# A change to a kernel

A Trainium2 kernel in raw Bass. Each change is traced through the code before it is run; then its result is given, and at the end why.

## The inputs

From the reference program:

~~~python
D_MODEL = 1024
BATCH = 1
SEQ = 256
DEPTH = 1
DEC_BATCH = 8
DEC_SEQ = 4
PAST_LEN = 2048
PAGE_SIZE = 128
LRU_WIDTH = D_MODEL
LRU_HEADS = 16
LRU_HEAD_DIM = LRU_WIDTH // LRU_HEADS
CONV_WIDTH = 4
LRU_C = 8.0
POOL_WIDTH = D_MODEL
POOL_WINDOWS = (2, 4, 8, 16)
POOL_GROUPS = len(POOL_WINDOWS)
POOL_GROUP_DIM = POOL_WIDTH // POOL_GROUPS
POOL_BUF = max(POOL_WINDOWS) - 1
N_EXPERTS = 32
TOP_K = 4
D_EXPERT = D_MODEL
SWIGLU_LIMIT = 7.0
SWIGLU_ALPHA = 1.702
PLE_DIM = 256
EPS = 1e-6
IN_COLS = LRU_WIDTH + POOL_WIDTH + 2 * D_MODEL
kernel_name = "hybrid_rglru_pool_moe_decode_step"
~~~

The reference program's inputs, by name, type and shape:

~~~text
x_prompt: float32 [1, 256, 1024]
x_sample: float32 [8, 4, 1024]
p_prompt: float32 [1, 1, 256, 256]
p_sample: float32 [1, 8, 4, 256]
state_lru_h: float32 [1, 8, 1024]
state_conv: float32 [1, 8, 3, 1024]
state_pool: float32 [1, 8, 15, 1024]
g_mix: float32 [1, 1024]
w_in: float32 [1, 1024, 4096]
conv_w: float32 [1, 4, 1024]
conv_b: float32 [1, 1024]
w_rg_a: float32 [1, 16, 64, 64]
b_rg_a: float32 [1, 1024]
w_rg_x: float32 [1, 16, 64, 64]
b_rg_x: float32 [1, 1024]
lru_lambda: float32 [1, 1024]
pool_w: float32 [1, 4, 256, 256]
pool_scale: float32 [1, 1024]
w_proj_a: float32 [1, 1024, 1024]
w_proj_b: float32 [1, 1024, 1024]
w_out: float32 [1, 1024, 1024]
g_moe: float32 [1, 1024]
w_router: float32 [1, 1024, 32]
b_router: float32 [1, 32]
w_gate_up: float32 [1, 32, 1024, 2048]
b_gate_up: float32 [1, 32, 2048]
w_down: float32 [1, 32, 1024, 1024]
b_down: float32 [1, 32, 1024]
g_ple: float32 [1, 1024]
w_ple_gate: float32 [1, 1024, 1024]
w_ple: float32 [1, 256, 1024]
g_ple_post: float32 [1, 1024]
g_final: float32 [1024]
~~~

## The kernel

This version passes the check below. Parts that the changes do not touch are left out, as marked.

~~~python
from contextlib import ExitStack
import concourse.bass as bass
from concourse import mybir
ALU = mybir.AluOpType
ACT = mybir.ActivationFunctionType
AX = mybir.AxisListType
F32 = mybir.dt.float32
BF16 = mybir.dt.bfloat16
I32 = mybir.dt.int32
U32 = mybir.dt.uint32
P = 128
D = 1024
KC = D // P
SEQ = 256
DB, DS = 8, 4
NTOK = SEQ + DB * DS
TT = 3
# ... lines 18 to 26 left out
NE = 32
TOPK = 4
CAP = 64
PASSES = -(-NTOK // CAP)
NCH = NE * PASSES
# ... lines 32 to 40 left out
CHUNK_BANK = {"gate": 0, "hT": 0, "up": 1, "out": 2}
B_S, B_Y = 3, [4, 5, 6, 7, 3]
B_X = [6, 7]
FIRST_INPUTS = [(("xg", "ahead"), B_X[0]), (("xg", 0), B_X[1]), (("xg", 2), B_X[0]), (("xg", 4), B_X[1])]
# ... lines 45 to 50 stand in the diff
GU_PIECES, PIECES = KC // 2, KC // 2 + 2
QUAD_PIECES = 4 * PIECES
BIAS_PARTS = 3
BIAS_ROWS = BIAS_PARTS * NE
# ... lines 55 to 71 left out
def plan_psum():
    turns, uses = {}, [0] * 8
    ring, at = [0, 1, 2, 7], [0]
    def take(name, bank=None):
# ... lines 76 to 86 left out
    at[0] = 1
# ... lines 88 to 110 left out
    late = [("state", i, h) for i in (2, 0, 1) for h in range(2)] + [("pT", t) for t in range(TT)] \
        + [("ple", t, h) for t in range(TT) for h in range(2)]
    late_uses = [0] * 8
    for i, name in enumerate(late):
        bank = 4 + i % 4
        turns[name] = (bank, uses[bank] + 2 * LATE_QUAD * (2 if bank in B_X else 1) + late_uses[bank])
        late_uses[bank] += 1
    return turns, uses, late_uses
# ... lines 119 to 129 left out
def hybrid_layer(nc, x_prompt, x_sample, p_prompt, p_sample, state_lru_h, state_conv, state_pool,
# ... lines 131 to 135 left out
    turns, bank_uses, late_uses = plan_psum()
    ctx = ExitStack()
    with ctx:
        def sb(name, shape, dt=F32):
            return ctx.enter_context(nc.sbuf_tensor(name, shape, dt))
# ... lines 141 to 143 left out
        ring = sb("ring", [P, SLOTS, KC, 512])
        x_tok = sb("x_tok", [P, TT, D])
        u_tok = sb("u_tok", [P, TT, D])
        work = sb("work", [P, 5, KC * NTOK])
        uT, ya, yb, ga, gb = (work[:, i, :].rearrange("p (c t) -> p c t", c=KC) for i in range(5))
        ident = sb("ident", [P, P])
        before = sb("before", [P, P], BF16)
        ones = sb("ones", [P, P], BF16)
        iota_cap = sb("iota_cap", [P, CAP])
        iota_pass = sb("iota_pass", [P, PASSES])
# ... lines 154 to 160 left out
        wrouter = sb("wrouter", [P, KC, NE])
        brouter = sb("brouter", [P, NE])
        vec = sb("vec", [P, NVEC])
        gain_pairs = sb("gain_pairs", [P, KC])
        lam = carve(12 * KC).rearrange("p (i c) -> p i c", i=12)
        expert_col = sb("expert_col", [P, NE + 1], BF16)
# ... lines 167 to 169 left out
        tails = sb("tails", [P, 2, KC, TAIL])
# ... lines 171 to 174 left out
        stat = sb("stat", [P, 5, 4, TT])
        root_spare = sb("root_spare", [P, TT])
        sig_spare = sb("sig_spare", [P, TT])
        logits = sb("logits", [P, TT, NE])
        top = sb("top", [P, TT, 8])
        topi = sb("topi", [P, TT, 8], U32)
        topf = sb("topf", [P, TT, 8])
        wts = sb("wts", [P, TT, 8])
        chosen = sb("chosen", [P, TT, NE])
        member = sb("member", [P, TT, NE], BF16)
# ... lines 185 to 191 stand in the diff
        flat_x = x_tok[:].rearrange("p t d -> p (t d)")
        xc, r_, i_, a_ = (flat_u[:, k * 2 * XC_W:(k + 1) * 2 * XC_W].rearrange("p (c w) -> p c w", c=2)
                          for k in range(4))
        xb, s1, s2 = (flat_x[:, k * 2 * XB_W:(k + 1) * 2 * XB_W].rearrange("p (c w) -> p c w", c=2)
# ... lines 196 to 204 left out
        xg = flat_w[:, 0:2 * KC * CAP].rearrange("p (i c s) -> p c i s", i=2, c=KC)
# ... lines 206 to 208 left out
        hT = sg.rearrange("p (c s) -> p c s", s=CAP)
# ... lines 210 to 215 left out
        below = sb("below", [P, PASSES])
        iota_slot = sb("iota_slot", [P, CAP])
# ... lines 218 to 226 left out
        sel = [flat_w[:, at:at + 2 * CAP] for at in (4 * W + 2 * D, 4 * W + 2 * D + 2 * CAP, 2 * D)]
# ... lines 228 to 235 left out
        filled = [sem(f"psum_filled{b}") for b in range(8)]
        emptied = [sem(f"psum_emptied{b}") for b in range(8)]
# ... lines 238 to 268 left out
        pick_gu_ready = sem("pick_gu_ready")
        pick_d_ready = sem("pick_d_ready")
# ... lines 271 to 311 left out
        def place(Q, i, q):
            at = PIECES * i + q
            if isinstance(Q, int) and Q == 0 and at < SLOTS:
                return at, 0
            return (at - 1) % SLOTS, Q * (QUAD_PIECES // SLOTS) + (at - 1) // SLOTS
        def piece_rows(Q, i, q):
            if isinstance(Q, int) and Q == 0 and PIECES * i + q == EXTRA:
                return extra_rows
            rows = whole_piece(place(Q, i, q)[0])
# ... lines 321 to 325 left out
        def wait_filled(eng, name):
            bank, turn = turns[name]
            eng.wait_ge(filled[bank], turn + 1)
# ... lines 329 to 334 left out
        def begin_chunk(eng, kind, n):
            bank, turn = chunk_turn(kind, n)
            eng.wait_ge(emptied[bank], turn + bank_uses[bank])
            return bank
        def chunk_filled(eng, kind, n):
            bank, turn = chunk_turn(kind, n)
            eng.wait_ge(filled[bank], turn + (bank_uses[bank] + 1))
            return bank
        def chunk_read(eng, kind, n):
            bank, turn = chunk_turn(kind, n)
# ... lines 345 to 352 stand in the diff
            return m * 2 + (bank_uses[bank] - 1 + (late_uses[bank] if late else 0))
        tail_turns = plan_tail()
        def wait_tail_filled(eng, name):
            bank, turn = tail_turns[name]
# ... lines 357 to 361 left out
        class Chain:
# ... lines 363 to 370 left out
            def link(self, ins):
                self.need(self(ins))
# ... lines 373 to 383 left out
        def _(sp):
            def piece(dst_slot, src):
                return sp.dma_start(ring[:, dst_slot, :, :], src.rearrange("(k p) c -> p k c", p=P))
            def front_piece_used(w, j):
                bank, turn = turns[last_product(w, j)]
                sp.wait_ge(filled[bank], turn + 1)
            for t in range(2):
                sp.dma_start(x_tok[:, t, :], x_prompt[0, P * t:P * t + P, :]).then_inc(x_landed[t], 16)
            sp.dma_start(x_tok[0:32, 2, :], x_sample.rearrange("b t d -> (b t) d")).then_inc(x_landed[2], 16)
            def half_piece(k0):
                rows = FRONT_IN["in"][P * k0:P * k0 + 4 * P, 0:512].rearrange("(k p) c -> p k c", p=P)
                return sp.dma_start(ring[:, FRONT[0][2], k0:k0 + 4, :], rows)
# ... lines 396 to 398 left out
            for w, j, s in FRONT[1:]:
                if (w, j) == ("in", 1):
                    for kind, wg in enumerate((w_rg_a, w_rg_x)):
                        heads = wg[0].rearrange("(c q) i j -> q i c j", q=2)
                        for q in range(2):
                            at = 64 * (q ^ kind)
                            sp.dma_start(gate_a[64 * q:64 * q + 64, :, at:at + 64], heads[q]) \
                                .then_inc(gates_landed, 16)
                    sp.wait_ge(hist_landed, 16 * 3)
                    sp.dma_start(poolw[:], pool_w[0].rearrange("g (k p) c -> p g k c", p=P)).then_inc(small_landed, 16)
                    sp.dma_start(wrouter[:], w_router[0].rearrange("(k p) e -> p k e", p=P)).then_inc(small_landed, 16)
                    sp.dma_start(brouter[:], b_router[0:1, :].partition_broadcast(P)).then_inc(small_landed, 16)
# ... lines 411 to 416 left out
            def piece_used(q, n):
                if q == GU_PIECES - 1 or q == PIECES - 1:
                    chunk_filled(sp, "up" if q < GU_PIECES else "out", n)
                else:
                    sp.wait_ge(piece_used_up[q], n + 1)
            def ring_place_used(quads, at):
                i, q = divmod(at + QUAD_PIECES - SLOTS, PIECES)
                piece_used(q, quads * 4 + i)
            def expert_piece(r, q, e):
                if q < GU_PIECES:
                    src = gu_rows[bass.ds(e * D + 2 * P * q, 2 * P), :].rearrange("(p k) c -> p (k c)", k=2)
                else:
                    src = dn_rows[bass.ds(e * D + 4 * P * (q - GU_PIECES), 4 * P), :] \
                        .rearrange("(p k) c -> p (k c)", k=4)
                sp.dma_start(whole_piece(r), src).then_inc(piece_landed[r], 16)
            def quad_pieces(quads, e0):
                for at in range(QUAD_PIECES):
                    ring_place_used(quads, at)
                    expert_piece((at - 1) % SLOTS, at % PIECES, e0 + at // PIECES)
            def extra_piece():
                i, q = divmod(EXTRA, PIECES)
                sp.wait_ge(bias_cast, BIAS_PARTS)
                sp.wait_ge(merged_ready, KC)
                src = w_gate_up[0, i, 2 * P * q:2 * P * q + 2 * P, :].rearrange("(p k) c -> p k c", k=2)
                for k in range(2):
                    sp.dma_start(extra_rows[k], src[:, k, :]).then_inc(extra_landed, 16)
            wait_filled(sp, ("gate", 3, 3))
            wait_filled(sp, ("pool", PG - 1, 1))
            sp.wait_ge(h_scanned, PG)
            sp.wait_ge(mult_ready, PG)
            wait_read(sp, ("z", 15))
# ... lines 448 to 452 left out
                    front_piece_used(*holder[s])
                expert_piece(at, at % PIECES, at // PIECES)
            for at in range(EXTRA + 1, QUAD_PIECES):
# ... lines 456 to 469 stand in the diff
                             .rearrange("(k p) c -> p k c", p=P)).then_inc(t_landed, 16)
            for t in range(TT):
                sp.wait_ge(y_ready, t + 1)
                dst = y_prompt[0, P * t:P * t + P, :] if t < 2 else y_sample.rearrange("b t d -> (b t) d")
                sp.dma_start(dst, y_tok[0:ROWS[t], t, :]).then_inc(y_stored, 16)
            sp.wait_ge(y_stored, 16 * TT)
        @block.gpsimd
        def _(pool):
# ... lines 478 to 485 left out
            nc.gpsimd.iota(iota_cap[:], pattern=[[1, CAP]], base=0, channel_multiplier=0,
                           allow_small_or_imprecise_dtypes=True).then_inc(consts_set, 1)
            nc.gpsimd.iota(iota_slot[:], pattern=[[1, CAP]], base=1, channel_multiplier=0,
                           allow_small_or_imprecise_dtypes=True).then_inc(consts_set, 1)
            nc.gpsimd.iota(iota_pass[:], pattern=[[CAP, PASSES]], base=0, channel_multiplier=0,
# ... lines 491 to 493 left out
            for dst, src in ((raw_hist[0:DB * PB, :], state_pool[0].rearrange("b t d -> (b t) d")),
                             (raw_hist[DB * PB:P, :], state_lru_h[0]),
                             (raw_conv[0:DB * (CONV - 1), :], state_conv[0].rearrange("b t d -> (b t) d"))):
                pool.dma_start(dst, src).then_inc(hist_landed, 16)
# ... lines 498 to 506 left out
            for i in range(BIAS_PARTS):
                pool.dma_start(bias[NE * i:NE * i + NE, 0:2 * D], b_gate_up[0]).then_inc(bias_landed, 16)
                pool.dma_start(bias[NE * i:NE * i + NE, 2 * D:3 * D], b_down[0]).then_inc(bias_landed, 16)
# ... lines 510 to 528 left out
            for dst, src in stores:
                pool.dma_start(dst, src).then_inc(state_stored, 16)
# ... lines 531 to 543 left out
        def _(pe):
# ... lines 545 to 549 left out
            def turn_block(bank, col, src, rows, width=P):
                return pe.transpose(ps[0:width, bank, col:col + rows], src, ident[0:rows, 0:rows])
            def product(name, pairs, out):
# ... lines 553 to 555 left out
                mm.then_inc(filled[b], 1)
# ... lines 557 to 560 left out
            def channel_block(name, s, c, rhs):
                col = (c % 4) * P
                if name == ("z", z_order()[0]):
# ... lines 564 to 570 left out
                    mm.then_inc(filled[b], 1)
# ... lines 572 to 574 left out
            def column_products(kind, t, rows, weights):
# ... lines 576 to 581 left out
                for k, row in enumerate(rows):
                    if kind == "out":
                        pe.wait_ge(merged_ready, k + 1)
                    for name, w, b in zip(names, weights, banks):
                        mm = pe.matmul(ps[column_half(name), b, :], row, w[k], start=(k == 0),
                                       stop=(k == len(rows) - 1))
                        if k == len(rows) - 1:
                            mm.then_inc(filled[b], 1)
            pe.wait_ge(consts_set, 6)
            def turn_input(c, t):
                b = turns[("uT", c)][0]
                mm = turn_block(b, t * P, x_tok[0:ROWS[t], t, c * P:c * P + P], ROWS[t])
                if t == TT - 1:
                    mm.then_inc(filled[b], 1)
            for t in range(TT):
# ... lines 597 to 599 left out
                if t == 1:
                    pe.wait_ge(vec_landed[0], 16 * len(shares[0]))
                    b = begin("vec0")
                    turn_block(b, 0, raw_vec[0:V_LAM, :], V_LAM).then_inc(filled[b], 1)
# ... lines 604 to 608 left out
            mm.then_inc(filled[b], 1)
# ... lines 610 to 612 left out
            def turn_histories():
                pe.wait_ge(hist_landed, 16 * 3)
                for i in range(3):
# ... lines 616 to 619 left out
                    mm.then_inc(filled[b], 1)
            seen = {0}
            for n, c in enumerate(z_order()):
# ... lines 623 to 627 left out
                if n == 1:
                    pe.wait_ge(vec_landed[1], 16 * len(shares[1]))
                    b = begin("vec1")
                    turn_block(b, 0, raw_vec[0:NVEC, :], NVEC).then_inc(filled[b], 1)
# ... lines 632 to 662 left out
            def turn_residual(t, h):
# ... lines 664 to 667 left out
                mm.then_inc(filled[b], 1)
            logits_bank = begin("logits")
            def router_logits(t):
# ... lines 671 to 678 left out
                mm.then_inc(filled[logits_bank] if t == TILES[-1] else logits_ready, 1)
            def out_block(half, t, ks, b):
# ... lines 681 to 683 left out
                if KC - 1 in ks:
                    mm.then_inc(filled[b], 1)
# ... lines 686 to 709 left out
            tile_ranks(ranks, 0, [2]).then_inc(filled[ranks], 1)
# ... lines 711 to 726 left out
            gather_ahead(range(1, 4)).then_inc(filled[inputs_ahead], 1)
# ... lines 728 to 733 left out
            mm.then_inc(filled[b], 1)
            def turn_state(i, src):
                for h in range(2):
# ... lines 737 to 739 left out
                    mm.then_inc(filled[b], 1)
            def turn_tails():
# ... lines 742 to 745 left out
                for t in range(TT):
# ... lines 747 to 749 left out
                    mm.then_inc(filled[b], 1)
# ... lines 751 to 756 left out
            def half(g):
                return slice(g * CAP, g * CAP + CAP)
            def gather(m, late):
                pe.wait_ge(sel_ready, m + 1)
                for b in B_X:
                    pe.wait_ge(emptied[b], inputs_gathered(b, m, late) - 1)
                    for c in range(4):
                        for t in TILES:
                            mm = gather_block(b, 4 * B_X.index(b) + c, t, t == TILES[0], t == TILES[-1])
                    mm.then_inc(filled[b], 1)
            def turn_hidden(n):
# ... lines 768 to 770 left out
                mm.then_inc(filled[b], 1)
            h_fours = up.rearrange("p (c k) -> p k c", k=4)
            h_blocks = [h_fours[:, k, :] for k in range(4)]
            def begin_sums(kind, n, pick, at):
                b = begin_chunk(pe, kind, n)
                for g in range(2):
                    pe.matmul(ps[half(g), b, :], pick[0:BIAS_ROWS, :],
                              bias_parts[0:BIAS_ROWS, at + 512 * g:at + 512 * g + 512],
                              start=True, stop=False)
            def gather_last_tile(c0):
# ... lines 781 to 783 left out
                mm.then_inc(filled[b], 1)
            def gather_rest():
# ... lines 786 to 789 left out
                mm.then_inc(filled[b], 1)
            def weigh_gate_up(Q, i, m, late):
                first = isinstance(m, int) and m == 0
                for k in range(KC):
                    if first and i == 0 and k == 2:
                        gather_rest()
                    if first and i == 0 and k in (0, 2, 4):
                        wait_read(pe, ("xg", k))
                    elif i % 2 == 0 and k % 4 == 0 and not first:
                        b = B_X[k // 4]
                        pe.wait_ge(emptied[b], inputs_gathered(b, m, late))
                    q = k // 2
                    if k % 2 == 0:
                        rows = piece_rows(Q, i, q)
                        if rows is extra_rows:
                            pe.wait_ge(extra_landed, 32)
                        else:
                            s, turn = place(Q, i, q)
                            pe.wait_ge(piece_landed[s], turn * 16 + 16)
                    for kind, at in (("gate", 0), ("up", D)):
# ... lines 810 to 814 left out
                        if k == KC - 1:
                            mm.then_inc(filled[b], 1)
                    if k % 2 == 1 and k < KC - 1:
                        mm.then_inc(piece_used_up[q], 1)
            def weigh_down(Q, i):
                b = CHUNK_BANK["out"]
                for j in range(2):
                    q = GU_PIECES + j
                    s, turn = place(Q, i, q)
# ... lines 824 to 826 left out
                        for g in range(2):
                            mm = pe.matmul(ps[half(g), b, :], hT[:, 4 * j + k, :],
                                           whole_piece(s)[:, at + 512 * g:at + 512 * g + 512],
                                           start=False, stop=(4 * j + k == KC - 1))
# ... lines 831 to 847 stand in the diff
                    begin_sums("gate", n, pick_gu, 0)
                    begin_sums("up", n, pick_gu, D)
                    if isinstance(n, int) and n == 0:
                        pe.wait_ge(sel_ready, 1)
                        gather_last_tile(0)
                        gather_last_tile(2)
                    weigh_gate_up(Q, i, m, late or (embeds and i == 2))
                    if i % 2 == 0 and not (isinstance(m, int) and m == 0):
                        add_pair(m, late or (embeds and i == 2))
                    if embeds and i == 0:
# ... lines 858 to 864 stand in the diff
                    if i % 2 == 1:
                        pe.wait_ge(sel_w_ready, m + 1)
                        pe.wait_ge(emptied[B_S], m * 2 + bank_uses[B_S])
                        for t in range(TT):
                            mm = pe.transpose(ps[:, B_S, t * P:t * P + P], sel_w[:, t, :], ident[:])
                        mm.then_inc(filled[B_S], 1)
                    pe.wait_ge(pick_d_ready, n + 1)
                    begin_sums("out", n, pick_d[:], 2 * D)
                    chunk_read(pe, "hT", n)
                    weigh_down(Q, i)
            pe.wait_ge(bias_cast, BIAS_PARTS)
            quad(0, False)
            pe.wait_ge(passes_ready, 1)
            passes = pe.value_load(passes_i[0:1, 0:1], min_val=1, max_val=PASSES)
# ... lines 879 to 898 stand in the diff
                    for c in range(4):
                        mm = turn_block(b, c * P, x2[0:ROWS[t], t, (4 * h + c) * P:(4 * h + c) * P + P], ROWS[t])
                    mm.then_inc(t_filled[b], 1)
            pe.wait_ge(t_landed, 16 * 4)
# ... lines 903 to 923 left out
        def _(act):
# ... lines 925 to 955 left out
            def lru_gates(p):
                if p:
                    act.wait_ge(h_scanned, p)
                for kind, dst, bias in ((0, r_, V_BRA), (1, i_, V_BRX)):
                    for i in range(2):
                        c = 2 * p + i
                        for q in range(2):
# ... lines 963 to 965 left out
                            ins = nc.scalar.activation(dst[own, i, :], ps[src, b, 0:XC_W], ACT.Sigmoid,
# ... lines 967 to 977 left out
                for i in range(2):
                    last = nc.scalar.activation(r_[:, i, :], r_[:, i, :], ACT.Tanh,
                                                scale=lam[:, 7, 2 * p + i:2 * p + i + 1])
                last.then_inc(decay_ready, 1)
# ... lines 982 to 985 left out
            def lru_out(p):
                act.wait_ge(h_scanned, p + 1)
                for i in range(2):
                    nc.scalar.copy(ya[:, 2 * p + i, 0:SEQ], xc[:, i, 0:SEQ])
                    last = nc.scalar.copy(ya[:, 2 * p + i, SEQ:NTOK].rearrange("p (b t) -> p b t", b=DB),
                                          xc[:, i, SEQ:XC_W].rearrange("p (b w) -> p b w", b=DB)[:, :, CONV - 1:])
                last.then_inc(ya_ready, 1)
# ... lines 993 to 998 left out
            def z_gate(c):
                b = wait_filled(act, ("z", c))
                dst = ga[:, c - 16, :] if c < 24 else gb[:, c - 24, :]
                nc.scalar.activation(dst, ps[:, b, 0:NTOK], ACT.Sigmoid).then_inc(emptied[b], 1)
# ... lines 1003 to 1035 left out
            def keep_channels(t, h):
                b = wait_filled(act, ("xT", t, h))
                dst = uT[:, :, tok(t)] if t != TILES[-1] else xT_last
                nc.scalar.copy(dst[:, 4 * h:4 * h + 4, :],
# ... lines 1040 to 1080 left out
            def keep_tails():
                for h in range(2):
                    wait_filled(act, ("state", 2, h))
                for i in (2, 0, 1):
                    for h in range(2):
                        b = wait_filled(act, ("state", i, h))
                        dst = state_h[:, 512 * h:512 * h + 512] if i == 2 else \
                            state_z[0:TAIL, i, 512 * h:512 * h + 512]
                        nc.scalar.copy(dst, ps[0:TAIL, b, :]).then_inc(emptied[b], 1)
# ... lines 1090 to 1112 left out
            def quad(Q, begins=False, embeds=False):
                for i in range(4):
                    n, m = Q * 4 + i, Q * 2 + i // 2
                    if embeds and i == 2:
                        embedding_squares()
                    chunk_read(act, "gate", n)
                    nc.scalar.activation(sg, gate, ACT.Sigmoid, scale=ALPHA).then_inc(sig_ready, 1)
                    if embeds and i == 0:
                        keep_tails()
                    if embeds and i == 1:
                        keep_embedding()
                    keep_hidden(n)
                    if begins and i == EXTRA // PIECES:
                        copy_residual()
                    if i % 2 == 1:
                        act.wait_ge(filled[B_S], m * 2 + (bank_uses[B_S] + 1))
                        nc.scalar.copy(sel_wT.rearrange("p t s -> p (t s)"), ps[:, B_S, 0:TT * P]) \
                            .then_inc(emptied[B_S], 1)
                    b = chunk_filled(act, "out", n)
                    rows = o_pair[CAP * (i % 2):CAP * (i % 2) + CAP, :]
                    nc.scalar.copy(rows[:, 0:512], ps[0:CAP, b, :])
                    nc.scalar.copy(rows[:, 512:1024], ps[CAP:2 * CAP, b, :]).then_inc(emptied[b], 1)
            quad(0, begins=True)
            act.wait_ge(passes_ready, 1)
            passes = act.value_load(passes_i[0:1, 0:1], min_val=1, max_val=PASSES)
# ... lines 1138 to 1153 stand in the diff
            act.wait_ge(means[3], 1)
            nc.scalar.activation(stat[:, 3, 2, :], stat[:, 3, 1, :], ACT.Sqrt).then_inc(roots[3], 1)
            act.wait_ge(x2_squared, 1)
            for t in range(TT):
# ... lines 1158 to 1173 left out
        def _(dve):
# ... lines 1175 to 1181 left out
            step.link(V.memset(xa[:].rearrange("p b (c w) -> p (b c) w", c=2)[:, :, 0:CONV - 1], 0.0))
            def mean(g, rows, cols):
                V.tensor_scalar(stat[0:rows, g, 1, cols], stat[0:rows, g, 0, cols], 1.0 / D, EPS,
                                ALU.mult, ALU.add).then_inc(means[g], 1)
            dve.wait_ge(x_landed[1], 16)
            step.link(V.tensor_tensor(u_tok[:, 1, :], x_tok[:, 1, :], x_tok[:, 1, :], ALU.mult))
            step.link(V.tensor_reduce(stat[:, 0, 0, 1:2], u_tok[:, 1, :], AX.X, ALU.add))
# ... lines 1189 to 1205 left out
            for i in range(BIAS_PARTS):
                rows = slice(NE * i, NE * i + NE)
                V.tensor_copy(expert_col[rows, 0:NE], ident[rows, rows])
                V.tensor_copy(expert_col[rows, NE:NE + 1], ident[rows, NE * i:NE * i + 1])
# ... lines 1210 to 1216 left out
            step.link(V.tensor_scalar(L[0], lm, -1.0, None, ALU.mult))
            V.tensor_tensor(L[1], lm, L[0], ALU.max).then_inc(lam_abs, 1)
            step.link(V.tensor_scalar(L[3], L[0], 0.0, None, ALU.max))
            dve.wait_ge(lam_exp, 1)
            step.link(V.tensor_scalar(L[4], L[2], 2.0, None, ALU.add))
            step.link(V.reciprocal(L[5], L[4]))
            step.link(V.tensor_tensor(L[8], L[2], L[5], ALU.mult))
            step.link(V.tensor_tensor(L[9], L[8], L[8], ALU.mult))
            step.link(V.tensor_scalar(L[10], L[9], 1.0 / 17, None, ALU.mult))
            for m in range(15, 1, -2):
                step.link(V.scalar_tensor_tensor(out=L[10], in0=L[10], scalar=1.0 / m, in1=L[9], op0=ALU.add,
                                                 op1=ALU.mult))
            step.link(V.scalar_tensor_tensor(out=L[11], in0=L[10], scalar=1.0, in1=L[8], op0=ALU.add, op1=ALU.mult))
            step.link(V.scalar_tensor_tensor(out=L[11], in0=L[11], scalar=2.0, in1=L[3], op0=ALU.mult, op1=ALU.add))
            V.tensor_scalar(L[6], L[11], -8.0, None, ALU.mult)
            V.tensor_scalar(L[7], L[11], 8.0, None, ALU.mult).then_inc(lam_set, 1)
            def conv(p):
# ... lines 1234 to 1238 left out
                for k in range(CONV):
                    for i in range(2):
# ... lines 1241 to 1243 left out
                        if k == 0:
                            ins = V.tensor_scalar(xc[:, i, :], src, w, vec[:, V_CB + c:V_CB + c + 1],
                                                  ALU.mult, ALU.add)
                        else:
                            step.need(before_[i])
                            ins = V.scalar_tensor_tensor(out=xc[:, i, :], in0=src, scalar=w, in1=xc[:, i, :],
# ... lines 1250 to 1254 left out
            def pooling(g):
                for i in range(2):
                    wait_read(dve, ("z", 8 + 2 * g + i))
                src, dst, spare = xb, s1, s2
                for lev in range(g + 1):
# ... lines 1260 to 1262 left out
                    src, dst, spare = dst, (spare if lev == 0 else src), None
# ... lines 1264 to 1272 left out
                for i in range(2):
                    own = [prompt_samples(t[:, i, :], PB)[1][:, :, PB:] for t in (src, xb)]
                    last = V.scalar_tensor_tensor(out=mixed[:, i, SEQ:].rearrange("p (b t) -> p b t", b=DB),
                                                  in0=own[0], scalar=1.0 / w, in1=own[1],
                                                  op0=ALU.mult, op1=ALU.subtract)
                last.then_inc(mixed_ready, 1)
            def lru(p):
# ... lines 1280 to 1282 left out
                step.link(V.tensor_tensor(sq, flat[0], flat[0], ALU.mult))
                V.scalar_tensor_tensor(out=sq, in0=sq, scalar=1.0, in1=flat[1], op0=ALU.add, op1=ALU.mult) \
# ... lines 1285 to 1291 left out
                step.link(V.memset(r_[:, :, 0:1], 1.0))
                step.link(V.tensor_tensor(flat[2], flat[2], flat[1], ALU.mult))
                step.link(V.tensor_copy(i_[:, :, SEQ:].rearrange("p c (b w) -> p c b w", b=DB)[:, :, :, CONV - 2],
                                        hist_h[:, 2 * p:2 * p + 2, :]))
                for i in range(2):
                    last = V.tensor_tensor_scan(out=xc[:, i, :], data0=a_[:, i, :], data1=i_[:, i, :], initial=0.0,
                                                op0=ALU.mult, op1=ALU.add)
                last.then_inc(h_scanned, 1)
# ... lines 1300 to 1304 left out
            V.tensor_tensor(wrouter[:], wrouter[:], vec[:, V_GMOE:V_GMOE + KC].unsqueeze(2).to_broadcast([P, KC, NE]),
# ... lines 1306 to 1312 left out
            for c in range(KC):
# ... lines 1314 to 1317 left out
                V.tensor_tensor(ga[:, c, :], ga[:, c, :], gb[:, c, :], ALU.add).then_inc(merged_ready, 1)
                if c in (1, 3):
                    i = (c + 1) // 2
                    rows = BIAS_ROWS - NE * i
# ... lines 1322 to 1325 left out
            def turned(dst, bank, t, at):
                return V.tensor_tensor(dst, ps[:, bank, :].rearrange("p (c t) -> p c t", c=4)[:, :, 0:ROWS[t]],
                                       vec[:, at:at + 4].unsqueeze(2).to_broadcast([P, 4, ROWS[t]]), ALU.mult)
# ... lines 1329 to 1334 left out
            def add_out(half, t):
                b = wait_filled(dve, ("out", half, t))
                x_half = x_tok[0:ROWS[t], t, 512 * half:512 * half + 512]
                V.tensor_tensor(x_half, x_half, ps[column_half(("out", half, t)), b, :], ALU.add) \
                    .then_inc(emptied[b], 1)
            def factor_of(t, at):
                dve.wait_ge(roots[1], at + 1)
                step.link(V.reciprocal(stat[0:ROWS[t], 1, 3, t:t + 1], stat[0:ROWS[t], 1, 2, t:t + 1]))
# ... lines 1343 to 1345 left out
            def choose(t, at):
# ... lines 1347 to 1352 left out
                ins = V.scalar_tensor_tensor(out=logits[0:R, t, :], in0=ps[0:R, b, t * NE:t * NE + NE],
                                             scalar=stat[0:R, 1, 3, t:t + 1], in1=brouter[0:R, :],
                                             op0=ALU.mult, op1=ALU.add)
# ... lines 1356 to 1358 left out
                else:
                    step.link(ins)
                step.link(V.max(top[0:R, t, :], logits[0:R, t, :]))
                step.link(V.max_index(topi[0:R, t, :], top[0:R, t, :], logits[0:R, t, :]))
                step.link(V.tensor_copy(topf[0:R, t, :], topi[0:R, t, :]))
                step.link(V.tensor_tensor(onehot[:, t, :, :], iota_cap[:, 0:NE].unsqueeze(1).to_broadcast([P, TOPK, NE]),
                                          topf[:, t, 0:TOPK].unsqueeze(2).to_broadcast([P, TOPK, NE]), ALU.is_equal))
                step.link(V.tensor_reduce(chosen[:, t, :], onehot[:, t, :, :].rearrange("p k e -> p e k"), AX.X,
                                          ALU.add))
                V.tensor_copy(member[:, t, :], chosen[:, t, :]).then_inc(member_ready, 1)
                V.tensor_scalar(wts[0:R, t, 6:7], top[0:R, t, 0:1], -1.0, None, ALU.mult).then_inc(top_ready, 1)
            def column(buf, t, n):
                return buf[:, t, n:n + 1] if isinstance(n, int) else buf[:, t, bass.ds(n, 1)]
            def select_tile(t, n):
                for i in range(2):
                    last = V.tensor_scalar(sel[t][:, CAP * i:CAP * i + CAP], iota_slot[:], column(slot, t, n + i),
                                           stat[:, 1, 3, t:t + 1], ALU.is_equal, ALU.mult)
                return last
            def slots_of(name, tiles):
                b = wait_filled(dve, name)
                return V.scalar_tensor_tensor(out=slot[:, tiles, 0:NE],
                                              in0=ps[:, b, 0:TT * NE].rearrange("p (t e) -> p t e", t=TT)[:, tiles, :],
                                              scalar=1.0, in1=chosen[:, tiles, :], op0=ALU.add, op1=ALU.mult)
            def pick_expert(dst, e):
                col = expert_col[0:BIAS_ROWS, bass.ds(e, 1)] if not isinstance(e, int) else expert_col[0:BIAS_ROWS, e:e + 1]
                return V.tensor_copy(dst[0:BIAS_ROWS, :], col.to_broadcast([BIAS_ROWS, CAP]))
            pick_expert(pick_gu, 0).then_inc(pick_gu_ready, 1)
            add_out(0, 2)
            add_out(1, 2)
            mean_of(2, 0)
            factor_of(2, 0)
            add_out(0, 0)
# ... lines 1391 to 1397 left out
            step.link(V.tensor_scalar(half_sums[:, 0:1], half_sums[:, 0:1], 1.0 / D, EPS, ALU.mult, ALU.add))
# ... lines 1399 to 1406 left out
            V.tensor_scalar(stat[:, 1, 1, 1:2], half_sums[:, 1:2], 1.0 / D, half_sums[:, 0:1], ALU.mult, ALU.add) \
# ... lines 1408 to 1411 left out
            step.link(slots_of("rank", slice(1, 2)))
# ... lines 1413 to 1416 left out
            for c0 in (0, 2):
                inputs = wait_filled(dve, ("xg", c0))
                for c in (c0, c0 + 1):
                    ins = V.scalar_tensor_tensor(out=xg[:, c, :, :], in0=gathered_block(inputs, c),
# ... lines 1421 to 1433 stand in the diff
                .then_inc(emptied[inputs], 1)
            step.link(V.tensor_scalar(below[0:1, :], iota_pass[0:1, :], passes_f[0:1, 0:1], None, ALU.is_lt))
            step.link(V.tensor_reduce(passes_f[0:1, 1:2], below[0:1, :], AX.X, ALU.add))
            step.link(V.tensor_reduce(passes_f[0:1, 2:3], below[0:1, 1:PASSES], AX.X, ALU.add))
            V.tensor_copy(passes_i[0:1, 0:2], passes_f[0:1, 1:3]).then_inc(passes_ready, 1)
            dve.wait_ge(wts_raw, TT)
            step.link(V.reciprocal(wts[:, :, 5:6], wts[:, :, 4:5]))
            step.link(V.tensor_tensor(wts[:, :, 0:TOPK], wts[:, :, 0:TOPK], wts[:, :, 5:6].to_broadcast([P, TT, TOPK]),
                                      ALU.mult))
            step.link(V.tensor_tensor(weighted, onehot, wts[:, :, 0:TOPK].unsqueeze(3)
                                      .to_broadcast([P, TT, TOPK, NE]), ALU.mult))
            step.link(V.tensor_reduce(comb[:], weighted.rearrange("p t k e -> p t e k"), AX.X, ALU.add))
            def gathered(m, late):
                for h, b in enumerate(B_X):
                    dve.wait_ge(filled[b], inputs_gathered(b, m, late))
                    own = slice(4 * h, 4 * h + 4)
# ... lines 1450 to 1460 stand in the diff
                            ins.then_inc(emptied[bank], 1)
            def scale_embedding():
                dve.wait_ge(g_post_landed, 16)
                dve.wait_ge(roots[2], 1)
                step.link(V.reciprocal(stat[:, 2, 3, :], stat[:, 2, 2, :]))
                for t in range(TT):
                    R = ROWS[t]
# ... lines 1468 to 1479 stand in the diff
                        select_tile(TILES[-1], n + 1).then_inc(sel_ready, 1)
                    pick_expert(pick_d[:], e).then_inc(pick_d_ready, 1)
                    if i % 2 == 0:
                        for q in range(2):
                            for t in range(TT):
                                last = V.tensor_scalar(sel_w[:, t, CAP * q:CAP * q + CAP], iota_slot[:],
                                                       column(slot, t, n + q), column(comb, t, e + q),
                                                       ALU.is_equal, ALU.mult)
                        last.then_inc(sel_w_ready, 1)
                    if embeds and i == 2:
                        dve.wait_ge(squares[2], TT)
                        mean(2, P, slice(0, TT))
                    if embeds and i == 3:
                        scale_embedding()
                    b = chunk_filled(dve, "gate", n)
                    V.tensor_scalar(gate, ps[:, b, :], LIMIT, None, ALU.min).then_inc(emptied[b], 1)
                    dve.wait_ge(sig_ready, n + 1)
                    V.tensor_tensor(gate, gate, sg, ALU.mult).then_inc(swish_ready, 1)
                    b = chunk_filled(dve, "up", n)
                    V.tensor_scalar(up, ps[:, b, :], LIMIT, -LIMIT, ALU.min, ALU.max).then_inc(emptied[b], 1)
                    dve.wait_ge(swish_ready, n + 1)
# ... lines 1501 to 1526 stand in the diff
                    turned(x2T[:, 4 * h:4 * h + 4, tok(t)], b, t, V_GPLE + 4 * h).then_inc(t_emptied[b], 1)
            dve.wait_ge(squares[3], TT)
            mean(3, P, slice(0, TT))
# ... lines 1530 to 1532 left out
            for t in range(TT):
                R = ROWS[t]
                for h in range(2):
# ... lines 1536 to 1538 left out
                    step.link(V.tensor_tensor(s, s, ple[0:R, t, 512 * h:512 * h + 512], ALU.mult))
                    ins = V.tensor_tensor(x_half, x_half, s, ALU.add)
# ... lines 1541 to 1543 left out
                step.link(inverse_root(4, t))
# ... lines 1545 to 1568 left out
~~~

## The check

Each version is built for the chip and then run in the instruction-level simulator with its race detector on. The run must end, and the outputs must be finite and agree with the reference within bounds. A version can fail by a data race, a semaphore race, a deadlock, NaN or inf, wrong values, a read of memory that it has not written, or a refusal by the build. The simulator fills memory that was never written with NaN and refuses most reads of bytes that still belong to an earlier tile.

## Change 1, to the kernel above

~~~diff
--- before.py
+++ after.py
@@ -45,6 +45,7 @@
 PAIRS = NE // 2
 QUADS = NE // 4
 LATE_QUAD = 4
+LAST = NE - 4
 EXTRA = SLOTS
 TILES = [2, 0, 1]
 GATE_LOADS, SMALL_LOADS = 4, 3
@@ -185,7 +186,7 @@
         comb = sb("comb", [P, TT, NE])
         pick_d = sb("pick_d", [P, CAP], BF16)
         pick_gu = sb("pick_gu", [P, CAP], BF16)
-        slot = sb("slot", [P, TT, NCH + 2])
+        slot = sb("slot", [P, TT, NCH + 4])
         passes_f = sb("passes_f", [P, 4])
         passes_i = sb("passes_i", [P, 2], I32)
         flat_u = u_tok[:].rearrange("p t d -> p (t d)")
@@ -345,8 +346,9 @@
             eng.wait_ge(emptied[bank], turn + (bank_uses[bank] + 1))
         def pair_bank(t, h):
             return B_Y[2 * t + h] if t < TT - 1 else B_Y[-1]
-        def sums_before(bank, m, late):
-            return (m * 2 if bank == B_S or bank in B_X else m) + (bank_uses[bank] - 1 + (late_uses[bank] if late else 0))
+        def sums_before(bank, m, late, final=False):
+            return (m * 2 if bank == B_S or bank in B_X else m) + \
+                (bank_uses[bank] - 1 + (late_uses[bank] if late else 0) - (1 if final and bank in B_X else 0))
         def inputs_gathered(bank, m, late):
             if isinstance(m, int) and m == 0:
                 return bank_uses[bank]
@@ -456,14 +458,15 @@
                 i, q = divmod(at - SLOTS - (1 if at <= 2 * SLOTS else 0), PIECES)
                 piece_used(q, i)
                 expert_piece((at - 1) % SLOTS, at % PIECES, at // PIECES)
-            with sp.Fori(0, QUADS - 1) as quads:
+            with sp.Fori(0, QUADS - 2) as quads:
                 quad_pieces(quads, quads * 4 + 4)
             sp.wait_ge(passes_ready, 1)
             more = sp.value_load(passes_i[0:1, 1:2], min_val=0, max_val=PASSES - 1)
             with sp.If(more > 0):
                 with sp.Fori(0, more) as c:
                     with sp.Fori(0, QUADS) as q4:
-                        quad_pieces(c * QUADS + q4 + (QUADS - 1), q4 * 4)
+                        quad_pieces(c * QUADS + q4 + (QUADS - 2), q4 * 4)
+            quad_pieces(more * QUADS + (QUADS - 2), LAST)
             for q in range(4):
                 ring_place_used(more * QUADS + (QUADS - 1), q // 2)
                 sp.dma_start(quarter(q), w_ple_gate[0][256 * q:256 * q + 256, :]
@@ -831,17 +834,17 @@
                     if j == 0:
                         mm.then_inc(piece_used_up[q], 1)
                 mm.then_inc(filled[b], 1)
-            def add_pair(m, late):
+            def add_pair(m, late, final=False):
                 chunk_read(pe, "out", m * 2 - 1)
                 for t in range(TT):
                     for h in range(2):
                         bank = pair_bank(t, h)
-                        pe.wait_ge(emptied[bank], sums_before(bank, m, late))
+                        pe.wait_ge(emptied[bank], sums_before(bank, m, late, final))
                         mm = pe.matmul(ps[column_half(("y", t, h)), bank, :], sel_wT[:, t, 0:ROWS[t]],
                                        o_pair[:, 512 * h:512 * h + 512], start=True, stop=True)
                         if t < TT - 1 or h == 1:
                             mm.then_inc(filled[bank], 1)
-            def quad(Q, late, embeds=False):
+            def quad(Q, late, embeds=False, last=False):
                 for i in range(4):
                     n, m = Q * 4 + i, Q * 2 + i // 2
                     pe.wait_ge(pick_gu_ready, n + 1)
@@ -858,7 +861,7 @@
                         turn_tails()
                     if embeds and i == 1:
                         embed()
-                    if i % 2 == 1:
+                    if i % 2 == 1 and not (last and i == 3):
                         gather(m + 1, late or embeds)
                     pe.wait_ge(hidden_ready, n + 1)
                     turn_hidden(n)
@@ -879,20 +882,21 @@
             with pe.Fori(1, LATE_QUAD) as Q:
                 quad(Q, False)
             quad(LATE_QUAD, False, embeds=True)
-            with pe.Fori(LATE_QUAD + 1, QUADS) as Q:
+            with pe.Fori(LATE_QUAD + 1, QUADS - 1) as Q:
                 quad(Q, True)
             with pe.If(passes > 1):
                 with pe.Fori(1, passes) as c:
                     with pe.Fori(0, QUADS) as q4:
-                        quad(c * QUADS + q4, True)
-            add_pair(passes * PAIRS, True)
+                        quad(c * QUADS + q4 - 1, True)
+            quad(passes * QUADS - 1, True, last=True)
+            add_pair(passes * PAIRS, True, final=True)
             def begin_tail(name):
                 bank, turn = tail_turns[name]
                 if turn:
                     pe.wait_ge(t_emptied[bank], turn)
                 return bank
             for bank in B_Y:
-                pe.wait_ge(emptied[bank], sums_before(bank, passes * PAIRS, True) + 1)
+                pe.wait_ge(emptied[bank], sums_before(bank, passes * PAIRS, True, final=True) + 1)
             for t in range(TT):
                 for h in range(2):
                     b = begin_tail(("x2T", t, h))
@@ -1138,16 +1142,17 @@
             with act.Fori(1, LATE_QUAD) as Q:
                 quad(Q)
             quad(LATE_QUAD, embeds=True)
-            with act.Fori(LATE_QUAD + 1, QUADS) as Q:
+            with act.Fori(LATE_QUAD + 1, QUADS - 1) as Q:
                 quad(Q)
             with act.If(passes > 1):
                 with act.Fori(1, passes) as c:
                     with act.Fori(0, QUADS) as q4:
-                        quad(c * QUADS + q4)
+                        quad(c * QUADS + q4 - 1)
+            quad(passes * QUADS - 1)
             for t in range(TT):
                 for h in range(2):
                     bank = pair_bank(t, h)
-                    act.wait_ge(emptied[bank], sums_before(bank, passes * PAIRS, True) + 1)
+                    act.wait_ge(emptied[bank], sums_before(bank, passes * PAIRS, True, final=True) + 1)
                 if t:
                     act.wait_ge(squares[3], t)
                 square_sums(3, t, x2[0:ROWS[t], t, :], square_tail)
@@ -1421,13 +1426,16 @@
                                                  scalar=gain_pairs[:, c:c + 1], in1=xg[:, c, :, :],
                                                  op0=ALU.mult, op1=ALU.add)
                 ins.then_inc(emptied[inputs], 1)
-            step.link(V.memset(slot[:, :, NCH:NCH + 2], 0.0))
+            step(V.tensor_copy(slot[:, :, NCH:NCH + 4], slot[:, :, LAST:NE]))
             V.tensor_reduce(passes_f[0:1, 0:1], ps[0:1, b, TT * NE:TT * NE + NE], AX.X, ALU.max) \
                 .then_inc(emptied[b], 1)
             wait_read(dve, "rank")
-            for c in range(1, PASSES):
-                step(V.tensor_scalar(slot[:, :, c * NE:c * NE + NE], slot[:, :, 0:NE], float(-CAP * c), None,
-                                            ALU.add))
+            for c in range(PASSES - 1, 0, -1):
+                at = LAST + NE * (c - 1)
+                first = NE - LAST if c == 1 else 0
+                step.link(V.tensor_scalar(slot[:, :, at + first:at + NE], slot[:, :, first:NE], float(-CAP * c), None,
+                                          ALU.add))
+            step.link(V.tensor_scalar(slot[:, :, LAST:NE], slot[:, :, 0:NE - LAST], float(-CAP), None, ALU.add))
             inputs = wait_filled(dve, ("xg", 4))
             V.tensor_tensor(xg[:, 4:8, :, :], ps[:, inputs, :].rearrange("p (c i s) -> p c i s", c=4, i=2),
                             gain_pairs[:, 4:8].unsqueeze(2).unsqueeze(3).to_broadcast([P, 4, 2, CAP]), ALU.mult) \
@@ -1450,11 +1458,11 @@
                     gains = gain_pairs[:, own].unsqueeze(2).unsqueeze(3).to_broadcast([P, 4, 2, CAP])
                     V.tensor_tensor(xg[:, own, :, :], ps[:, b, :].rearrange("p (c i s) -> p c i s", c=4, i=2), gains,
                                     ALU.mult).then_inc(emptied[b], 1)
-            def add_pair(m, late):
+            def add_pair(m, late, final=False):
                 for t in range(TT):
                     for h in range(2):
                         bank = pair_bank(t, h)
-                        dve.wait_ge(filled[bank], sums_before(bank, m, late) + 1)
+                        dve.wait_ge(filled[bank], sums_before(bank, m, late, final) + 1)
                         x_half = x2[0:ROWS[t], t, 512 * h:512 * h + 512]
                         ins = V.tensor_tensor(x_half, x_half, ps[column_half(("y", t, h)), bank, :], ALU.add)
                         if t < TT - 1 or h == 1:
@@ -1468,12 +1476,14 @@
                     step(V.scalar_tensor_tensor(out=ple[0:R, t, :], in0=ple[0:R, t, :],
                                                 scalar=stat[0:R, 2, 3, t:t + 1], in1=g_post[0:R, :],
                                                 op0=ALU.mult, op1=ALU.mult))
-            def quad(Q, e0, late, embeds=False):
+            def quad(Q, e0, late, embeds=False, last=False):
                 for i in range(4):
                     n, m, e = Q * 4 + i, Q * 2 + i // 2, e0 + i
                     bank, turn = chunk_turn("out", n)
                     dve.wait_ge(filled[bank], turn + bank_uses[bank])
-                    if i % 2 == 0:
+                    if last and i >= 2:
+                        pass
+                    elif i % 2 == 0:
                         for t in TILES[:2]:
                             select_tile(t, n + 2)
                     else:
@@ -1501,26 +1511,30 @@
                     chunk_read(dve, "up", n)
                     V.scalar_tensor_tensor(out=up, in0=up, scalar=1.0, in1=gate, op0=ALU.add, op1=ALU.mult) \
                         .then_inc(hidden_ready, 1)
-                    pick_expert(pick_gu, e + 1).then_inc(pick_gu_ready, 1)
+                    if not (last and i == 3):
+                        pick_expert(pick_gu, e + 1).then_inc(pick_gu_ready, 1)
                     if i % 2 == 0 and not (isinstance(m, int) and m == 0):
                         if isinstance(m, int) and m == 1:
                             dve.wait_ge(x1_copied, TT)
                         add_pair(m, late or (embeds and i == 2))
-                    if i % 2 == 1:
+                    if i % 2 == 1 and not (last and i == 3):
                         gathered(m + 1, late or embeds)
             quad(0, 0, False)
             dve.wait_ge(passes_ready, 1)
             passes = dve.value_load(passes_i[0:1, 0:1], min_val=1, max_val=PASSES)
+            step.link(V.tensor_scalar(slot[:, :, bass.ds(passes * NE - (NE - LAST), NE - LAST)], slot[:, :, NCH:NCH + 4], 0.0, None,
+                                      ALU.add))
             with dve.Fori(1, LATE_QUAD) as Q:
                 quad(Q, Q * 4, False)
             quad(LATE_QUAD, LATE_QUAD * 4, False, embeds=True)
-            with dve.Fori(LATE_QUAD + 1, QUADS) as Q:
+            with dve.Fori(LATE_QUAD + 1, QUADS - 1) as Q:
                 quad(Q, Q * 4, True)
             with dve.If(passes > 1):
                 with dve.Fori(1, passes) as c:
                     with dve.Fori(0, QUADS) as q4:
-                        quad(c * QUADS + q4, q4 * 4, True)
-            add_pair(passes * PAIRS, True)
+                        quad(c * QUADS + q4 - 1, q4 * 4, True)
+            quad(passes * QUADS - 1, LAST, True, last=True)
+            add_pair(passes * PAIRS, True, final=True)
             for t in range(TT):
                 for h in range(2):
                     b = wait_tail_filled(dve, ("x2T", t, h))
~~~

### Trace

1. The diff, hunk by hunk.
 - `LAST = NE - 4` = 28.
 - `slot` grows from 162 to 164 columns, 24 bytes a partition.
 - `sums_before` gains `final`, which subtracts 1 for banks in `B_X` (6, 7).
 - SP: first loop 7 to 6 trips, overflow index base `QUADS - 2`, one extra `quad_pieces` at the end.
 - PE, ACT and DVE: the loop ends at quad 6, overflow quads are renumbered `c * QUADS + q4 - 1`, and a last quad `passes * QUADS - 1` is unrolled.
 - PE and DVE: the last quad drops the final look-ahead gather, select and gate/up pick; `add_pair(..., final=True)` follows, and the tail waits on `emptied` use the same flag.
 - DVE: the `slot` columns are laid out differently, columns 28..31 are saved at 160..163, and they are written back at a runtime offset.

2. Constants. NTOK = 288, so PASSES = ceil(288/64) = 5, NCH = 160, QUADS = 8, PAIRS = 16. New chunk order: n = 0..27 are experts 0..27 of pass 0; pass c ≥ 1 has n = 28+32(c-1)+e; the last four, n = 32·passes-4 onward, are experts 28..31 of pass 0.

3. Does `slot` match that order? The first copy saves columns 28..31 at 160..163. The loop runs c = 4, 3, 2, 1. For c = 4, `at` = 124 and columns 124..155 receive columns 0..31 minus 256. For c = 3 it is 92..123, for c = 2 it is 60..91. For c = 1, `first` = 4, and columns 32..59 receive 4..31 minus 64. Only then do columns 28..31 receive 0..3 minus 64. Columns 28..31 are read by all four trips before being overwritten, and no instruction's output overlaps its own input. The layout holds.

4. Are these writes ordered on DVE? The Trainium skill warns that the per-op drain does not make a same-engine read-after-write safe. The save uses plain `step(...)`, but every later trip is `step.link(...)`, which is `self.need(self(ins))`. `Chain`'s body is left out; if its count is cumulative, a wait on a later count covers the save as well. The overwrite of 28..31 therefore comes after the save and after the c = 1 read.
 The save now stands ahead of `wait_read(dve, "rank")`. It follows the `("xg", 0)` and `("xg", 2)` reads, whose `filled` comes from `gather_last_tile` after `pe.wait_ge(sel_ready, 1)`. That selection needs the slots of each tile, so they are written by then. Some `slots_of` lines are left out, but printed data flow forces this order.

5. The runtime restore: `slot[:, :, bass.ds(passes * NE - (NE - LAST), NE - LAST)]` from 160..163. With passes = 1 it targets 28..31; with 2, 60..63; with 5, 156..159. All lie inside 164 columns and never meet the source. `quad(0, ...)` has read at most column 3+2 = 5 by then, and the target columns would serve experts 0..3 of pass `passes`, which does not run, so nothing still needed is overwritten. The restore is linked before the DVE loops. The operand is fp32 SBUF on VectorE with one immediate, which is legal.

6. Is an unwritten column read? With passes = 1, quad 6 at i = 2 has n = 26 and selects columns 28 and 29: restored. The last quad has n = 28 at i = 0 and selects 30, 31; at i = 1 it selects n+1 = 30 and n+2 = 31; i = 2, 3 select nothing. With passes = 5 the same trip reads up to 159, also restored. Column 156..159 is touched only after that restore. The old zero columns are no longer needed.

7. SP. Trips 0..5 load experts 4..27 for quads 1..6. Overflow starts at index 6, meaning quad 7, with experts 0..31. The closing `quad_pieces(more * QUADS + (QUADS - 2), LAST)` fills quad 8·passes-1; for passes = 1 it waits on the use of chunks of quads 6 and the preceding slots, as the old seventh trip did. `ring_place_used(more * QUADS + (QUADS - 1), q // 2)` still meets the same total. Weights match the new expert order for every value of `passes`.

8. Semaphore counts at banks 6 and 7. Per m the bank carries one gather and one pair sum. Old sequence: gather(m), add_pair(m), gather(m+1), and so on, with a dummy gather(16·passes) before the final sum. PE skips it under `not (last and i == 3)`, and DVE skips `gathered(m + 1, ...)` under the same condition. One `filled` and one `emptied` vanish, and `final` subtracts exactly one in PE's wait, DVE's wait and both tail waits. For passes = 1 the final PE target is 32+base-1, which is reached after gather(15) and add_pair(15) have both been emptied. No deadlock.

9. Bank 3 is also in `B_Y`, with `m * 2`. Its second use is the `sel_w` transpose at odd i, which the last quad keeps on PE, ACT and DVE. No subtraction is needed. Banks 4 and 5 have only sums. Consistent.

10. `sel_ready` and `pick_gu_ready`. The last quad raises `sel_ready` only at i = 1, consumed by `gather(m + 1)` at i = 1. `pick_gu_ready` is raised at i = 0, 1, 2; PE waits `n + 1` at the start of each chunk, so chunk 31 waits for 32: one early pick plus 31. Equal. The `pick_d`, `sel_w` and `add_pair` steps stay in place.

11. Does the gate/up bias follow the new order? `pick_expert(pick_gu, e + 1)` names the next expert. Column 32 of `expert_col` is a copy of expert 0, serving the old wrap from 31 to 0. In the new order, e = 27 in quad 6 picks expert 28. With passes = 1 the next chunk is expert 28: right. With passes ≥ 2 the next chunk is expert 0 of pass 1, which gets expert 28's bias, and at the end e = 31 picks column 32, so the last quad's expert 28 starts with expert 0's bias. This is a real fault, reached only when some expert receives more than 64 of 288 tokens.

12. Is that branch reached? Average load is 288·4/32 = 36; independent draws spread by about sqrt(288·0.125·0.875) = 5.6, so a maximum near 50 is plausible. The router and its bias are inputs whose values are not given, so a skew cannot be excluded. The down bias uses `pick_expert(pick_d[:], e)` with the current e and is right in either case, and `comb` uses `e + q`, also right.

13. Register expressions: `c * QUADS + q4 - 1` is at least 7, and `passes * QUADS - 1` is formed from a `value_load` standing outside the `If` on PE, ACT and DVE. `isinstance(m, int)` is false there, so first-pair branches are not taken. Integer `e` takes the integer branches of `column` and `pick_expert`. Closed.

14. Weighing. No race, lost count or unwritten read follows for the one-pass path. The riskiest new access is the write-back of columns 28..31, closed by its `step.link` and by the earlier save. The only fault found is the gate/up bias at the turn between passes, which gives wrong values only with an expert above 64 tokens; the average of 36 makes one pass the more likely case. The forecast is a pass, with wrong values as the main alternative.

Verdict before the run: it passes the check (chance of passing: 72 in 100).

### Result

The version deadlocked.

~~~text
DeadlockException: Deadlock detected!
simulate(): machine quiescent with 9 timeline(s) still parked — deadlock:
  Core 0: PE waits for DVE, DVE waits for PE.
  The program has branches, so an instruction said to be still to come may never run.
  Core 0: PE is stuck at I-1866 (EventSemaphore, just before kernel.py:718): sel_ready (Sem169) is 2 and must be >= 3. DVE I-6169 (TensorScalarPtr, kernel.py:1379) would add 1, but comes 44 instructions after I-7483, where DVE is stuck; 4 more instructions would add to it.
  Core 0: DVE is stuck at I-7483 (FusedRegOps, just before kernel.py:1379): psum_filled2 (Sem110) is 21 and must be >= 22. PE I-1925 (Matmult, kernel.py:831) would add 1, but comes 53 instructions after I-1866, where PE is stuck; 20 more instructions would add to it.
  Core 0: PL is stuck at I-725 (EventSemaphore, just before kernel.py:533): psum_emptied6 (Sem122) is 12 and must be >= 27. DVE I-6150 (TensorTensor, kernel.py:1467) would add 1, but comes 35 instructions after I-7483, where DVE is stuck; 19 more instructions would add to it.
  Core 0: SP is stuck at I-7358 (FusedRegOps, just before kernel.py:433): piece_used_up4 (Sem140) is 3 and must be >= 4. PE I-1916 (Matmult, kernel.py:831) would add 1, but comes 45 instructions after I-1866, where PE is stuck; 20 mor
~~~

## Why change 1 failed

Another version passed the same check. Against the failing version (the hunks that bear on the fault; 3 others are left out):

~~~diff
--- before.py
+++ after.py
@@ -1476,19 +1478,19 @@
                     step(V.scalar_tensor_tensor(out=ple[0:R, t, :], in0=ple[0:R, t, :],
                                                 scalar=stat[0:R, 2, 3, t:t + 1], in1=g_post[0:R, :],
                                                 op0=ALU.mult, op1=ALU.mult))
-            def quad(Q, e0, late, embeds=False, last=False):
+            def quad(Q, e0, late, embeds=False, ends=False):
                 for i in range(4):
                     n, m, e = Q * 4 + i, Q * 2 + i // 2, e0 + i
                     bank, turn = chunk_turn("out", n)
                     dve.wait_ge(filled[bank], turn + bank_uses[bank])
-                    if last and i >= 2:
+                    if ends and i >= 2:
                         pass
                     elif i % 2 == 0:
                         for t in TILES[:2]:
                             select_tile(t, n + 2)
                     else:
                         select_tile(TILES[-1], n + 1).then_inc(sel_ready, 1)
-                    pick_expert(pick_d[:], e).then_inc(pick_d_ready, 1)
+                    pick_expert(pick_d[:], e, scaled=ends and i >= 2).then_inc(pick_d_ready, 1)
                     if i % 2 == 0:
                         for q in range(2):
                             for t in range(TT):
@@ -1511,30 +1513,30 @@
                     chunk_read(dve, "up", n)
                     V.scalar_tensor_tensor(out=up, in0=up, scalar=1.0, in1=gate, op0=ALU.add, op1=ALU.mult) \
                         .then_inc(hidden_ready, 1)
-                    if not (last and i == 3):
+                    if not (ends and i == 3):
                         pick_expert(pick_gu, e + 1).then_inc(pick_gu_ready, 1)
                     if i % 2 == 0 and not (isinstance(m, int) and m == 0):
                         if isinstance(m, int) and m == 1:
                             dve.wait_ge(x1_copied, TT)
                         add_pair(m, late or (embeds and i == 2))
-                    if i % 2 == 1 and not (last and i == 3):
+                    if i % 2 == 1 and not (ends and i == 3):
                         gathered(m + 1, late or embeds)
             quad(0, 0, False)
             dve.wait_ge(passes_ready, 1)
-            passes = dve.value_load(passes_i[0:1, 0:1], min_val=1, max_val=PASSES)
-            step.link(V.tensor_scalar(slot[:, :, bass.ds(passes * NE - (NE - LAST), NE - LAST)], slot[:, :, NCH:NCH + 4], 0.0, None,
+            more = dve.value_load(passes_i[0:1, 1:2], min_val=0, max_val=PASSES - 1)
+            step.link(V.tensor_scalar(slot[:, :, bass.ds(more * NE + LAST, NE - LAST)], slot[:, :, NCH:NCH + 4], 0.0, None,
                                       ALU.add))
             with dve.Fori(1, LATE_QUAD) as Q:
                 quad(Q, Q * 4, False)
             quad(LATE_QUAD, LATE_QUAD * 4, False, embeds=True)
             with dve.Fori(LATE_QUAD + 1, QUADS - 1) as Q:
                 quad(Q, Q * 4, True)
-            with dve.If(passes > 1):
-                with dve.Fori(1, passes) as c:
+            with dve.If(more > 0):
+                with dve.Fori(0, more) as c:
                     with dve.Fori(0, QUADS) as q4:
-                        quad(c * QUADS + q4 - 1, q4 * 4, True)
-            quad(passes * QUADS - 1, LAST, True, last=True)
-            add_pair(passes * PAIRS, True, final=True)
+                        quad(c * QUADS + q4 + (QUADS - 1), q4 * 4, True)
+            quad(more * QUADS + (QUADS - 1), LAST, True, ends=True)
+            add_pair(more * PAIRS + PAIRS, True, final=True)
             for t in range(TT):
                 for h in range(2):
                     b = wait_tail_filled(dve, ("x2T", t, h))
~~~

In the DVE `quad`, the new parameter `last` is overwritten by an older local of the same name. At i = 0, `last = V.tensor_scalar(sel_w[:, t, ...` rebinds it to an instruction. From then on `last` is no longer the argument `False`, and the message fits its being truthy. So in every DVE quad, i = 2 and 3 take `if last and i >= 2: pass`, and i = 3 also drops its `pick_gu` pick and `gathered(m + 1, ...)`.

`sel_ready` gets its first increment before quad 0 and the next at i = 1 of quad 0, making 2. PE at n = 3 (m = 1) calls `gather(2)`, which waits for `m + 1` = 3. With `gathered` skipped, DVE runs on into the Q = 1 loop and waits at n = 4 for `psum_filled2` >= 22. The value is 21: chunks 0 to 2 are done (`piece_used_up4` is 3), and chunk 3's `weigh_down` lies behind PE's stuck gather. Each waits for the other.

The rename to `ends` in the signature, the three tests and the call restores the skipped work, so it is a cure. The rule is Python's rebinding of a parameter, read from the code. A chip would be harmed too: the emitted program lacks the increment, and the Trainium skill's page on debugging hangs lists unsatisfiable semaphore waits as a cause (not run).

The trace in hindsight. Step 10 went wrong. It said that "The last quad raises `sel_ready` only at i = 1" and took the other quads as whole, assuming that `last` stays the argument passed in. No step asked what else the DVE `quad` binds to that name. The printed body has `last = V.tensor_scalar(sel_w[:, t, CAP * q:CAP * q + CAP]`, followed by `last.then_inc(sel_w_ready, 1)`, between the first test of `last` and the later ones. Tracing quad 0 through i = 2 and 3 on DVE would have shown the skip.

Step 8 is false for the same reason: "No deadlock" counted a `gathered` at every odd i outside the last quad, but DVE emits none at i = 3 of any quad. So is step 6, where quad 6 at i = 2 selects columns 28 and 29; that select is skipped. Step 10's count of `pick_gu_ready`, "one early pick plus 31", fails as well: with one pass, each of the eight quads raises it three times, 24 in all. Step 11's picks at e = 27 and e = 31 fall at i = 3 and are dropped in the failing version, and step 14's "No race, lost count or unwritten read" is false because of the lost counts.

The second fault, in step 11, seems to remain in the passing version: the call `pick_expert(pick_gu, e + 1)` is unchanged, so overflow expert 0 would get expert 28's gate/up bias, unless one of the hunks left out (the body of `pick_expert` with `scaled` is not printed) corrects it. The pass does not show whether a second pass was run.

To carry over. When a change adds a flag parameter to a Python function that emits instructions, search the whole body for assignments to that name before trusting any later test of it, and trace an ordinary call as well as the flagged one.
